# A change to a kernel

A Trainium2 kernel in raw Bass. Each change is traced through the code before it is run; then its result is given, and at the end why.

## The inputs

From the reference program:

~~~python
D_MODEL = 1024
BATCH = 1
SEQ = 256
DEPTH = 2
N_MIXERS = 4
N_PER_MIXER = tuple((DEPTH - m + N_MIXERS - 1) // N_MIXERS for m in range(N_MIXERS))
PLE_DIM = 256
ROPE_THETA = 10000.0
EPS = 1e-6
Q_BLOCK = 128
D_FF = (-((-8 * D_MODEL) // 3) + 255) // 256 * 256
GLA_HEADS = 4
GLA_DK = D_MODEL // 2
GLA_DV = D_MODEL
GLA_HK = GLA_DK // GLA_HEADS
GLA_HV = GLA_DV // GLA_HEADS
GLA_RANK = 16
GLA_TAU = 16.0
GLA_CHUNK = 64
GLA_IN = 2 * GLA_DK + 2 * GLA_DV + 2 * GLA_RANK
DIFF_HEAD_DIM = 64
DIFF_HEADS = D_MODEL // (2 * DIFF_HEAD_DIM)
DIFF_IN = 3 * D_MODEL
SSD_D_INNER = 2 * D_MODEL
SSD_HEAD_DIM = 64
SSD_HEADS = SSD_D_INNER // SSD_HEAD_DIM
SSD_GROUPS = 8
SSD_STATE = 128
SSD_CONV = 5
SSD_CHUNK = 128
SSD_CONV_DIM = SSD_D_INNER + 2 * SSD_GROUPS * SSD_STATE
SSD_IN = SSD_D_INNER + SSD_CONV_DIM + 2 * SSD_HEADS
DIL_PAIRS = ((128, 1), (512, 4), (2048, 16))
DIL_GROUPS = len(DIL_PAIRS)
DIL_HEADS = 16
DIL_HEAD_DIM = 64
DIL_WIDTH = DIL_HEADS * DIL_HEAD_DIM
def setup_inputs(seed=0):
    out = dict(first_inputs(seed))
    for name, value in second_inputs(seed + 1).items():
        if name != "x":
            out[name + "_2"] = value
    return out
def setup_inputs(seed=0):
    import zlib
    import numpy as np
    out = dict(_drawn_inputs(seed))
    spreads = {}
    factors = {'ple_norm': 4.369,
     'gla_b_gate_f': 8.0,
     'gla_b_gate_b': 8.0,
     'diff_lam_q1': 4.683,
     'diff_lam_k1': 6.922,
     'diff_lam_q2': 3.745,
     'diff_lam_k2': 6.36,
     'norm_g_2': 4.069,
     'q_norm_g_2': 8.0,
     'k_norm_g_2': 8.0}
    for name, (base, spread) in spreads.items():
        noise = np.random.default_rng([zlib.crc32(name.encode()), seed]).standard_normal(out[name].shape)
        drawn = base * np.exp(spread * noise) if base else spread * noise
        out[name] = jnp.asarray(drawn.astype(out[name].dtype))
    for name, factor in factors.items():
        out[name] = (out[name] * factor).astype(out[name].dtype)
    return out
~~~

## The kernel

This version passes the check below. Parts that the changes do not touch are left out, as marked.

~~~python
import math
from contextlib import ExitStack
import numpy as np
import concourse.bass as bass
from concourse import mybir
from concourse.alu_op_type import AluOpType as ALU
F32 = mybir.dt.float32
F32R = mybir.dt.float32r
U32 = mybir.dt.uint32
ACT = mybir.ActivationFunctionType
AXX = mybir.AxisListType.X
P = 128
SEQ, D = 256, 1024
TT = SEQ // P
KT = D // P
NW = 512
EPS = 1e-6
FF = (-((-8 * D) // 3) + 255) // 256 * 256
FKT = FF // P
FT = FF // 256
PLE = 256
HALF = D // 2
GLA_H, GLA_HK, GLA_HV, GLA_C, GLA_R = 4, 128, 256, 64, 16
GLA_K = GLA_H * GLA_HK
DF_H, DF_HD = 8, 64
# ... lines 26 to 46 stand in the diff
    END.append(END[-1] + _n)
# ... lines 48 to 53 stand in the diff
T_BANKS = (4, 5, 6, 7)
class Count:
    def __init__(self, sem):
        self.sem, self.value, self.turn, self.rate = sem, {}, None, {}
    def up(self, name, by=1):
        self.value[name] = self.value.get(name, 0) + by
        return self.value[name]
    def wait(self, eng, name, value):
        if self.turn is not None:
            eng.wait_ge(self.sem(name), self.turn * self.rate[name] + value)
        elif value > 0:
            eng.wait_ge(self.sem(name), value)
    def enter(self, turn, rate):
        self.turn, self.rate, self.before = turn, rate, dict(self.value)
    def leave(self, turns):
        for name, value in self.value.items():
            step = value - self.before.get(name, 0)
# ... lines 71 to 73 left out
def build(nc, stream, x, p, cols_d, rows_d, consts_d, wgate_d, out):
    ctx = ExitStack()
    with ctx:
        def sb(name, shape, dt=F32, scope=ctx):
            return scope.enter_context(nc.sbuf_tensor(name, shape, dt))
        sems = {}
        def sem(name):
            if name not in sems:
                sems[name] = ctx.enter_context(nc.semaphore(name))
            return sems[name]
        bank = [ctx.enter_context(nc.psum_tensor(f"bank{b}", [P, NW], F32)) for b in range(8)]
# ... lines 85 to 88 left out
        X = (sb("x_hi", [P, KT, SEQ], F32R), sb("x_lo", [P, KT, SEQ], F32R))
        Y = (sb("y_hi", [P, KT, SEQ], F32R), sb("y_lo", [P, KT, SEQ], F32R))
# ... lines 91 to 101 left out
        ident = consts[:, K_ID:K_ID + P]
# ... lines 103 to 107 left out
        qkT = sb("gla_qkT", [P, 2, GLA_H * SEQ], scope=s)
# ... lines 109 to 136 left out
        dtok = sb("df_tok", [P, 2, TT, NW], scope=s)
        dsq = sb("df_sq", [P, TT, NW], scope=s)
# ... lines 139 to 143 left out
        dss = sb("df_ss", [P, 3, TT * 8], scope=s)
# ... lines 145 to 157 left out
        mtok = sb("mb_tok", [P, 2, TT, NW], scope=s)
        msq = sb("mb_sq", [P, TT, NW], scope=s)
        mT = sb("mb_qkT", [P, 2, KT, SEQ], scope=s)
        mv = sb("mb_v", [P, TT, D], scope=s)
        mz = sb("mb_z", [P, TT, D], scope=s)
        mgain = sb("mb_gain", [P, 2], scope=s)
        mss = sb("mb_ss", [P, 3, TT * 8], scope=s)
# ... lines 165 to 175 stand in the diff
        @block.sync
        def _(sp):
            sp.dma_start(h[:, :, :], x.rearrange("(t p) d -> p t d", p=P)).then_inc(sem("x_in"), 16)
            sp.dma_start(consts[:, :], consts_d).then_inc(sem("consts_in"), 16)
            sp.dma_start(cols[:, :], cols_d).then_inc(sem("cols_in"), 16)
# ... lines 181 to 184 left out
            sp.dma_start(rows[:, :], rows_d.to_broadcast([P, N_ROWS])).then_inc(sem("rows_in"), 16)
# ... lines 186 to 192 left out
            for half in range(2):
                sp.wait_ge(sem("h_new"), 28 + 2 * (half + 1))
                sp.dma_start(out.rearrange("(t p) d -> p t d", p=P)[:, :, half * HALF:(half + 1) * HALF],
                             h[:, :, half * HALF:(half + 1) * HALF]).then_inc(sem("out_done"), 16)
            sp.wait_ge(sem("out_done"), 32)
        @block.gpsimd
        def _(pool):
            c = Count(sem)
            def power(src, mean, dst, n, scale, gain=None):
                nc.gpsimd.tensor_scalar(mean, src, scale, EPS, ALU.mult, ALU.add).then_inc(sem("pool_step"), 1)
                c.wait(pool, "pool_step", c.up("pool_step"))
                last = nc.gpsimd.tensor_tensor(dst, mean, neg_half[:, 0:n], ALU.pow)
                if gain is not None:
                    last.then_inc(sem("pool_step"), 1)
                    c.wait(pool, "pool_step", c.up("pool_step"))
                    last = nc.gpsimd.tensor_scalar(dst, dst, gain, None, ALU.mult)
                return last
            def row_norm(j):
# ... lines 211 to 213 left out
                c.wait(pool, "pool_step", c.up("pool_step"))
                power(ms[:, j, 0, :], ms[:, j, 1, :], rstd[:, j, :], TT, 1.0 / D).then_inc(sem("rstd"), 1)
            nc.gpsimd.memset(neg_half[:, :], -0.5).then_inc(sem("pool_step"), 1)
            c.wait(pool, "pool_step", c.up("pool_step"))
# ... lines 218 to 225 left out
            for t in range(4):
                pool.wait_ge(sem("df_ss"), TT * (t + 1))
                power(dss[:, 0, :], dss[:, 1, :], dss[:, 2, :], TT * 8, 1.0 / DF_HD).then_inc(sem("df_rstd"), 1)
# ... lines 229 to 235 left out
                pool.wait_ge(sem("mb_ss"), TT * (t + 1))
                power(mss[:, 0, :], mss[:, 1, :], mss[:, 2, :], TT * 8, 1.0 / MB_HD).then_inc(sem("mb_rstd"), 1)
        @block.scalar
        def _(act):
            c = Count(sem)
            pos = [0]
            A = nc.scalar.activation
            def split_to(end):
                for u in range(pos[0], min(end, UNITS)):
                    c.wait(act, f"raw{u % RAW}", 16 * (u // RAW + 1))
                    if u >= RING:
                        c.wait(act, "w_used", u - RING + 1)
                    w = 256 if u == 0 else 2 * NW
                    A(whi[:, u % RING, 0:w], raw[:, u % RAW, 0:w], ACT.Copy).then_inc(sem("w_hi"), 1)
                pos[0] = max(pos[0], min(end, UNITS))
            def lhs_hi(dst, gain, banks):
                for b in banks:
                    c.wait(act, "lhs_filled", c.up("lhs_filled"))
                    kt = 2 * (b - T_BANKS[0])
                    for k in range(2):
                        scale = 1.0 if gain is None else gain(kt + k)
                        last = A(dst[0][:, kt + k, :], bank[b][:, k * SEQ:(k + 1) * SEQ], ACT.Copy, scale=scale)
                    last.then_inc(sem("lhs_hi"), 1)
# ... lines 259 to 262 left out
                    act.wait_ge(sem("h_new"), 4 * (j - 1) + 2 * (half + 1))
# ... lines 264 to 268 left out
            def next_lhs(j, dst, tile):
                first = tile + 1
# ... lines 271 to 276 left out
            def evacuate(tile, j, dst, width, signal, func=ACT.Copy, scale=None):
                split_to(END[tile + 1] + AHEAD)
                act.wait_ge(sem("rstd"), j + 1)
                c.wait(act, "w_used", END[tile + 1])
                for t in range(TT):
                    A(dst(t), bank[2 * (tile % 2) + t][:, 0:width], func,
                      scale=(scale if scale is not None else rstd[:, j, :])[:, t:t + 1]).then_inc(sem(signal), 1)
# ... lines 284 to 328 left out
            def ffn(n, src):
# ... lines 330 to 332 left out
                def tile(t):
                    split_to(END[t + 1] + AHEAD)
                    c.wait(act, "w_used", END[t + 1])
                    for k in range(TT):
                        A(sg[:, (t - tin) % 2, k, :], bank[2 * (t % 2) + k][:, 0:256], ACT.Silu,
                          scale=rstd[:, j, k:k + 1]).then_inc(sem("ffn_silu"), 1)
# ... lines 339 to 380 left out
            for t in range(6):
                dst = (lambda k, t=t: dtok[:, t % 2, k, :]) if t < 4 else \
# ... lines 383 to 395 left out
                if t < 4:
                    if t:
                        act.wait_ge(sem("df_ss"), TT * t)
                    act.wait_ge(sem("df_in"), TT * (t + 1))
                    for k in range(TT):
                        A(dsq[:, k, :], dtok[:, t % 2, k, :], ACT.Square).then_inc(sem("df_sq"), 1)
            def df_exp(hd):
# ... lines 403 to 405 left out
                for m in range(2):
                    for q in range(TT):
                        A(dp[:, hd % 2, m, q, :], bank[T_BANKS[2 * (hd % 2) + m]][:, q * SEQ:(q + 1) * SEQ], ACT.Exp,
                          scale=DF_HD ** -0.5, bias=dstat[:, hd % 2, 4 + 2 * m + q:5 + 2 * m + q],
                          accum_out=dstat[:, hd % 2, 8 + 2 * m + q:9 + 2 * m + q]).then_inc(sem("df_exp"), 1)
            def df_copy(hd):
# ... lines 412 to 414 left out
                A(daT[:, hd % 2, :], bank[hd % 2][:, :], ACT.Copy).then_inc(sem("df_aT"), 1)
            act.wait_ge(sem("df_lam"), 2)
            A(lam[:, 2:4], lam[:, 0:2], ACT.Exp).then_inc(sem("df_lamexp"), 1)
            df_exp(0)
            for hd in range(DF_H):
# ... lines 420 to 422 left out
                if hd % 4 == 3:
                    act.wait_ge(sem("df_av"), hd + 1)
                    g = hd // 4
                    for q in range(TT):
                        A(do[:, q, g * NW:(g + 1) * NW], bank[2 + q][:, :], ACT.Copy).then_inc(sem("df_o"), 1)
            for g in range(2):
# ... lines 429 to 432 left out
                for q in range(TT):
                    A(dsq[:, q, :], do[:, q, g * NW:(g + 1) * NW], ACT.Square).then_inc(sem("df_osq"), 1)
            lhs_hi(X, lambda kt: cols[:, C_DF:C_DF + 1], T_BANKS)
            ffn(1, Y)
            def conv_tile(t):
                split_to(END[t + 1] + AHEAD)
                c.wait(act, "w_used", END[t + 1])
                for k in range(TT):
                    A(cact[:, (t - CV_IN) % 2, k, 0, :], bank[2 * (t % 2) + k][:, 2 * P:3 * P], ACT.Copy,
                      scale=rstd[:, 6, k:k + 1])
                    A(cact[:, (t - CV_IN) % 2, k, 1, :], bank[2 * (t % 2) + k][:, 3 * P:4 * P], ACT.Silu,
                      scale=rstd[:, 6, k:k + 1]).then_inc(sem("cv_act"), 1)
# ... lines 445 to 448 left out
            with act.Fori(0, 2) as i:
                c.enter(i, {"w_used": 8, "w_hi": 8, "cv_act": 4, **{f"raw{r}": 32 for r in range(RAW)}})
                conv_tile(CV_IN + 3)
                conv_tile(CV_IN + 4)
                c.leave(2)
# ... lines 454 to 501 stand in the diff
            c = Count(sem)
            pos = [0]
            V = nc.vector
            def split_to(end):
                for u in range(pos[0], min(end, UNITS)):
                    c.wait(dve, "w_hi", u + 1)
                    w = 256 if u == 0 else 2 * NW
                    V.tensor_tensor(wlo[:, u % RING, 0:w], raw[:, u % RAW, 0:w],
                                    whi[:, u % RING, 0:w].bitcast(F32), ALU.subtract).then_inc(sem("w_lo"), 1)
                pos[0] = max(pos[0], min(end, UNITS))
            def lhs_lo(dst, gain, banks):
                for b in banks:
                    c.wait(dve, "lhs_hi", c.up("lhs_hi"))
                    kt = 2 * (b - T_BANKS[0])
                    if gain is None:
                        V.tensor_tensor(dst[1][:, kt:kt + 2, :], bank[b][:, :].rearrange("p (k s) -> p k s", k=2),
                                        dst[0][:, kt:kt + 2, :].bitcast(F32), ALU.subtract)\
                            .then_inc(sem("lhs"), 1)
                        continue
                    for k in range(2):
                        last = V.scalar_tensor_tensor(dst[1][:, kt + k, :], bank[b][:, k * SEQ:(k + 1) * SEQ],
                                                      gain(kt + k), dst[0][:, kt + k, :].bitcast(F32),
                                                      ALU.mult, ALU.subtract)
                    last.then_inc(sem("lhs"), 1)
            def norm_gain(j):
                return lambda kt: cols[:, C_NORM + j * KT + kt:C_NORM + j * KT + kt + 1]
            def residual(tile, half):
                split_to(END[tile + 1] + AHEAD - 2)
                c.wait(dve, "w_used", END[tile + 1])
                for t in range(TT):
                    V.tensor_tensor(h[:, t, half * HALF:(half + 1) * HALF], h[:, t, half * HALF:(half + 1) * HALF],
                                    bank[2 * (tile % 2) + t][:, :], ALU.add).then_inc(sem("h_new"), 1)
# ... lines 534 to 553 left out
            for d in range(2):
                dve.wait_ge(sem("gla_exp"), 4 * (d + 1))
                V.tensor_tensor(qE[:, d, :], qkT[:, 0, :], grown[:, 0, :], ALU.mult).then_inc(sem("gla_gated"), 1)
# ... lines 557 to 578 left out
            for hd in range(GLA_H):
# ... lines 580 to 582 left out
                base = 6 * hd
# ... lines 584 to 612 left out
            def ffn(n, src):
                tin, tout, tple = layer(n)
                j = 3 * n + 1
                def product(t):
                    split_to(END[t + 1] + AHEAD)
                    for k in range(TT):
                        c.wait(dve, "ffn_silu", c.up("ffn_silu"))
                        V.scalar_tensor_tensor(mid[:, (t - tin) % 2, k, :], bank[2 * (t % 2) + k][:, 256:512],
                                               rstd[:, j, k:k + 1], sg[:, (t - tin) % 2, k, :],
                                               ALU.mult, ALU.mult).then_inc(sem("ffn_mid"), 1)
                def parts(t, kt, at):
                    b = T_BANKS[(t - tin) % 2]
                    src_ap = bank[b][:, :].rearrange("p (k s) -> p k s", k=2)
                    split_to(at + AHEAD)
                    c.wait(dve, "ffn_T_filled", c.up("ffn_T_filled"))
                    V.tensor_scalar(M[0][:, bass.ds(kt, 2), :], src_ap, 1.0, None, ALU.mult)\
                        .then_inc(sem("ffn_hi"), 1)
                    c.wait(dve, "ffn_hi", c.up("ffn_hi"))
                    V.tensor_tensor(M[1][:, bass.ds(kt, 2), :], src_ap, M[0][:, bass.ds(kt, 2), :].bitcast(F32),
                                    ALU.subtract).then_inc(sem("ffn_lhs"), 1)
# ... lines 633 to 651 left out
                V.tensor_tensor(PT[1][:, :, :], bank[6][:, :].rearrange("p (k s) -> p k s", k=2),
                                PT[0][:, :, :].bitcast(F32), ALU.subtract).then_inc(sem("pT"), 1)
                j += 1
                mixer_out(tout, j, src)
                for half in range(2):
                    t = tple + 2 * half
                    split_to(END[t + 2] + AHEAD - 2)
                    dve.wait_ge(sem("ple_sig"), TT * (2 * n + half + 1))
                    c.wait(dve, "w_used", END[t + 2])
# ... lines 661 to 663 left out
                    for k in range(TT):
                        dve.wait_ge(sem("ple_gated"), TT * (2 * n + half) + k + 1)
                        V.tensor_tensor(h[:, k, half * HALF:(half + 1) * HALF], h[:, k, half * HALF:(half + 1) * HALF],
                                        gated[:, k, :], ALU.add).then_inc(sem("h_new"), 1)
# ... lines 668 to 674 left out
            for w in range(2):
                for m in range(2):
                    g = rows[:, (R_GQ, R_GK)[w] + m * DF_HD:(R_GQ, R_GK)[w] + (m + 1) * DF_HD]
                    lo, hi = m * DF_HD, (m + 1) * DF_HD
                    V.tensor_tensor(rot[:, w, 0, :, lo:hi], cos, g.unsqueeze(1).to_broadcast([P, TT, DF_HD]), ALU.mult)
                    V.tensor_tensor(rot[:, w, 1, :, lo:lo + HD2], sin[:, :, 0:HD2],
                                    g[:, HD2:DF_HD].unsqueeze(1).to_broadcast([P, TT, HD2]), ALU.mult)
                    V.tensor_tensor(rot[:, w, 1, :, lo + HD2:hi], sin[:, :, HD2:DF_HD],
                                    g[:, 0:HD2].unsqueeze(1).to_broadcast([P, TT, HD2]), ALU.mult)\
                        .then_inc(sem("df_rot"), 1)
            lrow = rows[:, R_LAM:R_LAM + 4 * DF_HD].rearrange("p (a b e) -> p a b e", a=2, b=2)
            V.tensor_tensor(do[:, 0, 0:2 * DF_HD].rearrange("p (a e) -> p a e", a=2),
                            lrow[:, :, 0, :], lrow[:, :, 1, :], ALU.mult).then_inc(sem("df_lam"), 1)
# ... lines 688 to 699 stand in the diff
                    V.tensor_tensor(x3, x3, ss[:, 2, k * 8:(k + 1) * 8].unsqueeze(2).to_broadcast([P, 8, NW // 8]),
                                    ALU.mult).then_inc(sem(signal), 1)
# ... lines 702 to 708 stand in the diff
                    x4 = xt.rearrange("p (a u e) -> p a u e", a=8, u=2)
                    m4 = dm2[:, k, :].rearrange("p (a u e) -> p a u e", a=8, u=2)
                    sn = rot[:, w, 1, k, :].rearrange("p (m u e) -> p m u e", m=2, u=2)
                    dve.wait_ge(sem("df_unit"), TT * t + k + 1)
                    for u in range(2):
                        for m in range(2):
                            last = V.tensor_tensor(m4[:, m:8:2, u, :], x4[:, m:8:2, 1 - u, :],
                                                   sn[:, m, u, :].unsqueeze(1).to_broadcast([P, 4, HD2]), ALU.mult)
# ... lines 717 to 731 left out
            def df_max(hd):
# ... lines 733 to 741 left out
                V.tensor_scalar(stt[:, 4:8], stt[:, 0:4], -DF_HD ** -0.5, None, ALU.mult).then_inc(sem("df_max"), 1)
            def df_a(hd):
                stt = dstat[:, hd % 2, :]
                dve.wait_ge(sem("df_exp"), 4 * (hd + 1))
                V.reciprocal(stt[:, 12:16], stt[:, 8:12]).then_inc(sem("df_recip"), 1)
                dve.wait_ge(sem("df_recip"), 2 * hd + 1)
                V.tensor_scalar(stt[:, 0:2], stt[:, 14:16], lam[:, 5:6], None, ALU.mult).then_inc(sem("df_recip"), 1)
# ... lines 749 to 754 left out
                for q in range(TT):
                    dve.wait_ge(sem("df_p1"), TT * hd + q + 1)
                    V.scalar_tensor_tensor(da[:, hd % 2, q, :], dp[:, hd % 2, 0, q, :], stt[:, 12 + q:13 + q],
                                           dp[:, hd % 2, 1, q, :], ALU.mult, ALU.add).then_inc(sem("df_a"), 1)
# ... lines 759 to 763 left out
            for g in range(2):
                dve.wait_ge(sem("df_osq"), TT * (g + 1))
                for q in range(TT):
                    V.tensor_reduce(dss[:, 0, q * 4:(q + 1) * 4], dsq[:, q, :].rearrange("p (a e) -> p a e", a=4),
                                    AXX, ALU.add).then_inc(sem("df_oss"), 1)
                dve.wait_ge(sem("df_orstd"), g + 1)
                for q in range(TT):
                    o3 = do[:, q, g * NW:(g + 1) * NW].rearrange("p (a e) -> p a e", a=4)
                    V.tensor_tensor(o3, o3, dss[:, 2, q * 4:(q + 1) * 4].unsqueeze(2).to_broadcast([P, 4, P]),
                                    ALU.mult).then_inc(sem("df_y"), 1)
# ... lines 774 to 777 left out
            def conv_product(t):
                split_to(END[t + 1] + AHEAD)
                for k in range(TT):
                    c.wait(dve, "cv_act", c.up("cv_act"))
# ... lines 782 to 786 left out
            def conv_parts(t, blk, at):
# ... lines 788 to 790 left out
                c.wait(dve, "cv_T_filled", c.up("cv_T_filled"))
                def tap(k):
                    return cols[:, bass.ds(blk * CONV_K + (C_CONV + k), 1)]
                def step(ins):
                    ins.then_inc(sem("cv_step"), 1)
                    c.wait(dve, "cv_step", c.up("cv_step"))
# ... lines 797 to 804 left out
                V.tensor_tensor(Y[1][:, bass.ds(blk, 1), :], cc[:, 3, :].unsqueeze(1),
                                Y[0][:, bass.ds(blk, 1), :].bitcast(F32), ALU.subtract).then_inc(sem("cv_lhs"), 1)
# ... lines 807 to 817 left out
                c.leave(2)
            pos[0] += 8
            conv_parts(CV_IN + 6, 6, END[CV_IN + 7] + 2)
            conv_product(CV_IN + 7)
            conv_parts(CV_IN + 7, 7, END[CV_OUT] + 2)
# ... lines 823 to 839 stand in the diff
                V.tensor_reduce(mstat[:, hd % 2, 1:2], ms2[:, hd % 2, P:3 * P], AXX, ALU.max)\
                    .then_inc(sem("mb_rowmax"), 1)
# ... lines 842 to 870 stand in the diff
            T = nc.tensor
            free = {}
# ... lines 873 to 886 stand in the diff
                        c.wait(pe, *need[k])
                    u = END[tile] + k
                    c.wait(pe, "w_lo", u + 1)
                    each = 2 if width == NW else KT
                    for t in range(TT):
                        for kk in range(each):
                            kt = kt0 + 2 * k + kk
                            for i, (a, w) in enumerate(((0, whi), (0, wlo), (1, whi))):
# ... lines 895 to 902 stand in the diff
                        free[pair + t] = (signal, c.up(signal, by))
            def lhs_T(src, banks):
                need = []
                for b in banks:
                    claim(b)
                    for k in range(2):
                        for t in range(TT):
                            kt = 2 * (b - T_BANKS[0]) + k
                            last = T.transpose(bank[b][:, k * SEQ + t * P:k * SEQ + (t + 1) * P],
                                               src[:, t, kt * P:(kt + 1) * P], ident)
                    last.then_inc(sem("lhs_filled"), 1)
                    free[b] = ("lhs", c.up("lhs"))
                    need.append(free[b])
                return need
# ... lines 917 to 922 stand in the diff
                product(tile + 1, lhs, signal, hooks=[(2, lambda: got.extend(h_T(0, version)))])
                return got
            pe.wait_ge(sem("consts_in"), 16)
            pe.wait_ge(sem("x_in"), 16)
            need = lhs_T(h, T_BANKS)
            def z_T():
                pe.wait_ge(sem("gla_in"), 2)
                claim(4)
# ... lines 931 to 978 left out
            def gla_scores():
                for g in range(4):
                    d, t = divmod(g, 2)
                    claim(T_BANKS[g])
                    for hd in range(GLA_H):
                        at = slice(hd * SEQ + t * P, hd * SEQ + (t + 1) * P)
# ... lines 985 to 993 left out
            def gla_u(hd):
                plan = ((4, 0, 0, 0), (4, 1, 0, 2), (5, 0, 1, 2), (6, 0, 0, 1), (6, 1, 1, 1), (7, 0, 1, 3))
# ... lines 996 to 1006 left out
            def gla_o(hd):
# ... lines 1008 to 1010 left out
                at = slice((hd % 2) * GLA_HV, (hd % 2 + 1) * GLA_HV)
# ... lines 1012 to 1038 left out
            need = lhs_T(gr, T_BANKS)
            got = []
# ... lines 1041 to 1047 left out
            def ffn(n, src, got):
# ... lines 1049 to 1085 left out
                half0 = []
                need = [("ffn_lhs", FT * n + k + 1) for k in range(FT)]
# ... lines 1088 to 1099 left out
            half = ffn(0, X, got)
# ... lines 1101 to 1159 left out
            need = lhs_T(do, T_BANKS)
            got = chained(DF_OUT, X, "h_new", 4, need=need)
            half = ffn(1, Y, got)
            def cv_T(t):
                b = T_BANKS[(t - CV_IN) % 2]
                c.wait(pe, "cv_prod", TT * (t - CV_IN + 1))
# ... lines 1166 to 1176 left out
            for t in (CV_IN + 1, CV_IN + 2):
                product(t, X, "cv_prod", hooks=[(2, lambda t=t: cv_T(t - 1))])
            with pe.Fori(0, 2) as i:
                c.enter(i, {"w_lo": 8, "w_used": 8, "cv_prod": 4, "cv_lhs": 2})
                for t in (CV_IN + 3, CV_IN + 4):
                    product(t, X, "cv_prod", hooks=[(2, lambda t=t: cv_T(t - 1))])
                c.leave(2)
            for b, (name, value) in list(free.items()):
                free[b] = (name, value + {"cv_prod": 4, "cv_lhs": 2}.get(name, 0))
# ... lines 1186 to 1211 stand in the diff
                T.matmul(bank[b][:, P:3 * P], mT[r, 0, blk, P:SEQ], mT[r, 1, blk, :], start=True, stop=True)\
                    .then_inc(sem("mb_scores"), 1)
# ... lines 1214 to 1260 stand in the diff
            for j in range(0, size, of)]
def _constants():
    i = np.arange(P)
    same = (i[:, None] // GLA_C) == (i[None, :] // GLA_C)
    up = same & (i[:, None] <= i[None, :])
    down = same & (i[:, None] >= i[None, :])
    strict = same & (i[:, None] > i[None, :])
    half = DF_HD // 2
# ... lines 1269 to 1277 left out
def kernel(**inputs):
# ... lines 1279 to 1283 left out
    first = np.zeros((1, P, 2 * NW), np.float32)
    first[0, :, :z.shape[1]] = z
    def layer(n):
        gate, proj = _units(a["ple_w_gate"][n], _plain(D)), _units(a["ple_w_proj"][n], _plain(D))
        return [_units(a["ffn_w_in"][n], _grouped(2 * FF, 2, 256)), _units(a["ffn_w_out"][n], _plain(D)),
                gate[:KT // 2], proj[:1], gate[KT // 2:], proj[1:]]
    stream = np.concatenate(
# ... lines 1291 to 1297 stand in the diff
        [g.reshape(-1, P).T for g in norms + [a["gla_g_out"][0], a["diff_g_sub"][0]]]
        + [np.concatenate([a[g][0]] * 2)[:, None] for g in ("q_norm_g_2", "k_norm_g_2")]
        + [a["conv_w_2"][0].reshape(CONV_K, KT, P).transpose(2, 1, 0).reshape(P, -1)], 1)
    rows = np.concatenate([a["diff_g_q"][0].ravel(), a["diff_g_k"][0].ravel()]
                          + [a[f"diff_lam_{n}"][0] for n in ("q1", "k1", "q2", "k2")])[None]
    wgate = np.zeros((33, 2 * GLA_K), np.float32)
# ... lines 1304 to 1315 left out
~~~

## The check

Each version is built for the chip and then run in the instruction-level simulator with its race detector on. The run must end, and the outputs must be finite and agree with the reference within bounds. A version can fail by a data race, a semaphore race, a deadlock, NaN or inf, wrong values, a read of memory that it has not written, or a refusal by the build. The simulator fills memory that was never written with NaN and refuses most reads of bytes that still belong to an earlier tile.

## Change 1, to the kernel above

~~~diff
--- before.py
+++ after.py
@@ -26,21 +26,23 @@
 LAMBDA_INIT = 0.8 - 0.6 * math.exp(-0.3)
 MB_H, MB_HD = 16, 64
 CONV_K = 3
-TILES = [1] + [KT // 2] * 6 + [KT // 2] * 2 + [KT // 2] * FT + [FKT // 2] * 2 + [KT // 2, 1] * 2
+IN, OUT = KT // 2, [KT // 4] * 4
+LAYER = [IN] * FT + [FKT // 2] * 2 + [IN, 1] * 2
+TILES = [1] + [IN] * 6 + [IN] * 2 + LAYER
 GLA_IN, GLA_OUT, FFN_IN0 = 0, 7, 9
 FFN_OUT0 = FFN_IN0 + FT
 PLE0 = FFN_OUT0 + 2
 DF_IN = PLE0 + 4
-TILES += [KT // 2] * 8 + [KT // 2] * FT + [FKT // 2] * 2 + [KT // 2, 1] * 2
+TILES += [IN] * 6 + [IN] * 2 + LAYER
 DF_OUT = DF_IN + 6
 FFN_IN1 = DF_OUT + 2
 FFN_OUT1 = FFN_IN1 + FT
 PLE1 = FFN_OUT1 + 2
 CV_IN = PLE1 + 4
-TILES += [KT // 2] * 10
+TILES += [IN] * 8 + [IN] * 2
 CV_OUT = CV_IN + 8
 MB_IN = CV_OUT + 2
-TILES += [KT // 2] * 10
+TILES += [IN] * 8 + OUT
 MB_OUT = MB_IN + 8
 END = [0]
 for _n in TILES:
@@ -48,6 +50,23 @@
 UNITS = END[-1]
 RAW, RING = 4, 8
 AHEAD = 6
+def plan(first, tiles, steps):
+    base = END[first]
+    found = [(base + u, 1, n, step, arg) for u, row in steps.items() for n, (step, arg) in enumerate(row)]
+    found += [(END[first + t + 1], 0, 0, "tile", t) for t in range(tiles)]
+    return [(u, step, arg) for u, _, _, step, arg in sorted(found, key=lambda x: x[:3])]
+_steps = {1: [("second", 0)]}
+for _n, _u in enumerate((4, 8, 16, 20)):
+    for _step, _lag in (("sums", 0), ("unit", 1), ("qkT", 2)):
+        _steps.setdefault(_u + _lag, []).append((_step, _n))
+for _h in range(MB_H):
+    _u = 11 + _h if _h < 8 else 15 + _h
+    for _step, _lag in (("scores", 0), ("pT", 2), ("av", 3)):
+        _steps.setdefault(_u + _lag, []).append((_step, _h))
+for _u, _step in ((29, ("z", 0)), (31, ("half", 0)), (34, ("z", 1)), (35, ("half", 1))):
+    _steps.setdefault(_u, []).append(_step)
+MB_PLAN = plan(MB_IN, 8, _steps)
+MB_QK = (0, 1, 3, 4)
 C_NORM, C_GLA, C_DF, C_QG, C_KG, C_CONV, N_COLS = 0, 64, 66, 67, 68, 69, 69 + KT * CONV_K
 K_ID, K_TRI, K_MASK, K_COS, K_SIN, K_DIST, N_CONST = 0, 128, 384, 640, 768, 896, 896 + 384
 R_GQ, R_GK, R_LAM, N_ROWS = 0, 128, 256, 512
@@ -165,11 +184,11 @@
         mstat = sb("mb_stat", [P, 2, 4], scope=s)
         msum = sb("mb_sum", [P, TT, MB_H], scope=s)
         mrec = sb("mb_rec", [P, TT, MB_H], scope=s)
-        mo = sb("mb_o", [P, TT, NW], scope=s)
+        mo = sb("mb_o", [P, TT, D], scope=s)
+        ms2 = sb("mb_s", [P, 2, 3 * P], scope=s)
+        mp = sb("mb_p", [P, 3, 3 * P], scope=s)
         mpT = sb("mb_pT", [P, 2, 3 * P], scope=s)
         s.close()
-        ms2 = mtok[:, :, :, :].rearrange("p a t n -> p (a t) n")
-        mp = ms2
         block = ctx.enter_context(nc.Block())
         def layer(n):
             return (FFN_IN0, FFN_OUT0, PLE0) if n == 0 else (FFN_IN1, FFN_OUT1, PLE1)
@@ -454,48 +473,54 @@
             pos[0] += 8
             conv_tile(CV_IN + 7)
             next_lhs(7, X, CV_OUT)
-            for t in range(8):
-                split_to(END[MB_IN + t] + 1 + AHEAD)
-                if 2 <= t < 6:
-                    which = (t - 2) // 2
-                    for b in range(2):
-                        g = 2 * (t - 2) + b
-                        act.wait_ge(sem("mb_T_filled"), g + 1)
-                        if g == 0:
-                            act.wait_ge(sem("mb_gain"), 1)
-                        blk = 4 * ((t - 2) % 2) + 2 * b
-                        A(mT[:, which, blk:blk + 2, :],
-                          bank[T_BANKS[g % 4]][:, :].rearrange("p (a s) -> p a s", a=2), ACT.Copy,
-                          scale=mgain[:, which:which + 1]).then_inc(sem("mb_T"), 1)
-                func = ACT.Silu if t >= 6 else ACT.Copy
-                dst = (lambda k, t=t: mtok[:, t % 2, k, :]) if t < 4 else \
-                    (lambda k, t=t: (mv if t < 6 else mz)[:, k, (t % 2) * NW:(t % 2 + 1) * NW])
-                evacuate(MB_IN + t, 7, dst, NW, "mb_in", func=func)
-                if t < 4:
-                    if t:
-                        act.wait_ge(sem("mb_ss"), TT * t)
+            def mb_tile(t):
+                m = MB_QK.index(t) if t in MB_QK else None
+                if m is not None:
+                    if m >= 2:
+                        act.wait_ge(sem("mb_T_filled"), 2 * (m - 1))
+                    evacuate(MB_IN + t, 7, lambda k: mtok[:, m % 2, k, :], NW, "mb_in")
+                    if m:
+                        act.wait_ge(sem("mb_ss"), TT * m)
                     act.wait_ge(sem("mb_in"), TT * (t + 1))
                     for k in range(TT):
-                        A(msq[:, k, :], mtok[:, t % 2, k, :], ACT.Square).then_inc(sem("mb_sq"), 1)
+                        A(msq[:, k, :], mtok[:, m % 2, k, :], ACT.Square).then_inc(sem("mb_sq"), 1)
+                elif t < 6:
+                    evacuate(MB_IN + t, 7, lambda k: mv[:, k, t // 3 * NW:(t // 3 + 1) * NW], NW, "mb_in")
+                else:
+                    evacuate(MB_IN + t, 7, lambda k: mz[:, k, (t - 6) * NW:(t - 5) * NW], NW, "mb_in",
+                             func=ACT.Silu)
+            def mb_qkT(m):
+                for b in range(2):
+                    act.wait_ge(sem("mb_T_filled"), 2 * m + b + 1)
+                    blk = 4 * (m // 2) + 2 * b
+                    A(mT[:, m % 2, blk:blk + 2, :], bank[4 + b][:, :].rearrange("p (a s) -> p a s", a=2),
+                      ACT.Copy, scale=mgain[:, m % 2:m % 2 + 1]).then_inc(sem("mb_T"), 1)
             def mb_exp(hd):
                 act.wait_ge(sem("mb_max"), hd + 1)
-                if hd >= 2:
-                    act.wait_ge(sem("mb_pT_filled"), hd - 1)
+                if hd >= 3:
+                    act.wait_ge(sem("mb_pT_filled"), hd - 2)
                 for q in range(TT):
                     lo, hi = (0, P) if q == 0 else (P, 3 * P)
-                    A(mp[:, 2 + hd % 2, lo:hi], ms2[:, hd % 2, lo:hi], ACT.Exp, bias=mstat[:, hd % 2, 2 + q:3 + q],
+                    A(mp[:, hd % 3, lo:hi], ms2[:, hd % 2, lo:hi], ACT.Exp, bias=mstat[:, hd % 2, 2 + q:3 + q],
                       accum_out=msum[:, q, hd:hd + 1]).then_inc(sem("mb_exp"), 1)
             def mb_copy(hd):
                 act.wait_ge(sem("mb_pT_filled"), hd + 1)
                 if hd >= 2:
                     act.wait_ge(sem("mb_av"), hd - 1)
-                A(mpT[:, hd % 2, :], bank[hd % 2][:, 0:3 * P], ACT.Copy).then_inc(sem("mb_pT"), 1)
-            mb_exp(0)
-            for hd in range(MB_H):
-                if hd + 1 < MB_H:
-                    mb_exp(hd + 1)
-                mb_copy(hd)
-            lhs_hi(Y, None, T_BANKS)
+                A(mpT[:, hd % 2, :], bank[6][:, 0:3 * P], ACT.Copy).then_inc(sem("mb_pT"), 1)
+            act.wait_ge(sem("mb_gain"), 1)
+            for u, step, arg in MB_PLAN:
+                split_to(u + AHEAD)
+                if step == "tile":
+                    mb_tile(arg)
+                elif step == "qkT":
+                    mb_qkT(arg)
+                elif step == "scores":
+                    mb_exp(arg)
+                elif step == "pT":
+                    mb_copy(arg)
+                elif step == "half":
+                    lhs_hi(Y, None, (4, 5) if arg == 0 else (6, 7))
             split_to(UNITS)
         @block.vector
         def _(dve):
@@ -688,12 +713,12 @@
             dve.wait_ge(sem("df_lam"), 1)
             V.tensor_reduce(lam[:, 0:2], do[:, 0, 0:2 * DF_HD].rearrange("p (a e) -> p a e", a=2), AXX, ALU.add)\
                 .then_inc(sem("df_lam"), 1)
-            def head_norm(base, t, tok, sq, ss, sig_sq, sig_ss, sig_rstd, signal):
-                c.wait(dve, sig_sq, TT * (t + 1))
+            def head_sums(t, sq, ss, sig_sq, sig_ss):
+                dve.wait_ge(sem(sig_sq), TT * (t + 1))
                 for k in range(TT):
                     V.tensor_reduce(ss[:, 0, k * 8:(k + 1) * 8], sq[:, k, :].rearrange("p (a e) -> p a e", a=8),
                                     AXX, ALU.add).then_inc(sem(sig_ss), 1)
-                split_to(END[base + t + 1] + AHEAD + 1)
+            def head_unit(t, tok, ss, sig_rstd, signal):
                 dve.wait_ge(sem(sig_rstd), t + 1)
                 for k in range(TT):
                     x3 = tok[:, t % 2, k, :].rearrange("p (a e) -> p a e", a=8)
@@ -702,7 +727,9 @@
             dve.wait_ge(sem("df_rot"), 4)
             for t in range(4):
                 split_to(END[DF_IN + t + 1] + AHEAD)
-                head_norm(DF_IN, t, dtok, dsq, dss, "df_sq", "df_ss", "df_rstd", "df_unit")
+                head_sums(t, dsq, dss, "df_sq", "df_ss")
+                split_to(END[DF_IN + t + 1] + AHEAD + 1)
+                head_unit(t, dtok, dss, "df_rstd", "df_unit")
                 w = t // 2
                 for k in range(TT):
                     xt = dtok[:, t % 2, k, :]
@@ -823,17 +850,13 @@
             mixer_out(CV_OUT, 7, X)
             V.tensor_scalar(mgain[:, 0:1], cols[:, C_QG:C_QG + 1], MB_HD ** -0.5, None, ALU.mult)
             V.tensor_copy(mgain[:, 1:2], cols[:, C_KG:C_KG + 1]).then_inc(sem("mb_gain"), 1)
-            for t in range(4):
-                split_to(END[MB_IN + t + 1] + AHEAD)
-                head_norm(MB_IN, t, mtok, msq, mss, "mb_sq", "mb_ss", "mb_rstd", "mb_unit")
-            split_to(END[MB_IN + 8] + AHEAD - 2)
             def mb_max(hd):
                 slope = 2.0 ** (-8.0 * (hd + 1) / MB_H)
                 dve.wait_ge(sem("mb_scores"), hd + 1)
                 if hd >= 2:
                     dve.wait_ge(sem("mb_exp"), TT * (hd - 1))
                 V.scalar_tensor_tensor(ms2[:, hd % 2, 0:3 * P], consts[:, K_DIST:K_DIST + 3 * P], slope,
-                                       bank[T_BANKS[hd % 4]][:, 0:3 * P], ALU.mult, ALU.add)\
+                                       bank[4 + hd % 2][:, 0:3 * P], ALU.mult, ALU.add)\
                     .then_inc(sem("mb_biased"), 1)
                 dve.wait_ge(sem("mb_biased"), hd + 1)
                 V.tensor_reduce(mstat[:, hd % 2, 0:1], ms2[:, hd % 2, 0:P], AXX, ALU.max)
@@ -842,29 +865,38 @@
                 dve.wait_ge(sem("mb_rowmax"), hd + 1)
                 V.tensor_scalar(mstat[:, hd % 2, 2:4], mstat[:, hd % 2, 0:2], -1.0, None, ALU.mult)\
                     .then_inc(sem("mb_max"), 1)
-            def mb_out(g):
-                dve.wait_ge(sem("mb_exp"), TT * 8 * (g + 1))
-                V.reciprocal(mrec[:, :, 8 * g:8 * g + 8], msum[:, :, 8 * g:8 * g + 8]).then_inc(sem("mb_recip"), 1)
+            def mb_o(hd):
+                g = hd // 4
+                dve.wait_ge(sem("mb_exp"), TT * (hd + 1))
+                V.reciprocal(mrec[:, :, 4 * g:4 * g + 4], msum[:, :, 4 * g:4 * g + 4]).then_inc(sem("mb_recip"), 1)
                 dve.wait_ge(sem("mb_recip"), g + 1)
-                dve.wait_ge(sem("mb_av"), 8 * (g + 1))
-                for q in range(TT):
-                    V.tensor_tensor(mo[:, q, :].rearrange("p (a e) -> p a e", a=8),
-                                    bank[2 + q][:, :].rearrange("p (a e) -> p a e", a=8),
-                                    mrec[:, q, 8 * g:8 * g + 8].unsqueeze(2).to_broadcast([P, 8, MB_HD]), ALU.mult)\
-                        .then_inc(sem("mb_o"), 1)
-                for q in range(TT):
-                    dve.wait_ge(sem("mb_o"), TT * g + q + 1)
-                    V.tensor_tensor(mz[:, q, g * NW:(g + 1) * NW], mz[:, q, g * NW:(g + 1) * NW], mo[:, q, :],
-                                    ALU.mult).then_inc(sem("mb_y"), 1)
-            for hd in range(MB_H):
-                mb_max(hd)
-                if hd == 10:
-                    mb_out(0)
-            mb_out(1)
-            lhs_lo(Y, None, T_BANKS)
-            residual(MB_OUT, 0)
+                dve.wait_ge(sem("mb_av"), hd + 1)
+                V.tensor_tensor(mo[:, :, g * SEQ:(g + 1) * SEQ].rearrange("p q (a e) -> p q a e", a=4),
+                                bank[7][:, :].rearrange("p (q a e) -> p q a e", q=TT, a=4),
+                                mrec[:, :, 4 * g:4 * g + 4].unsqueeze(3).to_broadcast([P, TT, 4, MB_HD]), ALU.mult)\
+                    .then_inc(sem("mb_o"), 1)
+            def mb_y(g):
+                dve.wait_ge(sem("mb_o"), 2 * (g + 1))
+                dve.wait_ge(sem("mb_in"), TT * (7 + g))
+                V.tensor_tensor(mz[:, :, g * NW:(g + 1) * NW], mz[:, :, g * NW:(g + 1) * NW],
+                                mo[:, :, g * NW:(g + 1) * NW], ALU.mult).then_inc(sem("mb_y"), 1)
+            for u, step, arg in MB_PLAN:
+                split_to(u + AHEAD)
+                if step == "sums":
+                    head_sums(arg, msq, mss, "mb_sq", "mb_ss")
+                elif step == "unit":
+                    head_unit(arg, mtok, mss, "mb_rstd", "mb_unit")
+                elif step == "scores":
+                    mb_max(arg)
+                elif step == "av" and arg % 4 == 3:
+                    mb_o(arg)
+                elif step == "z":
+                    mb_y(arg)
+                elif step == "half":
+                    lhs_lo(Y, None, (4, 5) if arg == 0 else (6, 7))
             split_to(UNITS)
-            residual(MB_OUT + 1, 1)
+            residual(MB_OUT + 2, 0)
+            residual(MB_OUT + 3, 1)
         @block.tensor
         def _(pe):
             c = Count(sem)
@@ -873,14 +905,16 @@
             def claim(b):
                 if b in free:
                     c.wait(pe, *free[b])
-            def product(tile, lhs, signal, kt0=0, need=None, hooks=(), width=NW, by=1):
+            def product(tile, lhs, signal, kt0=0, need=None, hooks=(), width=NW, by=1, beside=None, part=None):
                 pair = 2 * (tile % 2)
                 hooks = dict(hooks)
                 n = TILES[tile]
                 for k in range(n):
+                    if beside is not None:
+                        beside(END[tile] + k)
                     if k in hooks:
                         hooks[k]()
-                    if k == 0:
+                    if k == 0 and part != 1:
                         claim(pair)
                         claim(pair + 1)
                     if need is not None and need[k] is not None:
@@ -895,8 +929,8 @@
                                 last = T.matmul(bank[pair + t][:, 0:width],
                                                 lhs[a][:, kt, t * P:(t + 1) * P],
                                                 w[:, u % RING, kk * width:(kk + 1) * width],
-                                                start=k == kk == i == 0,
-                                                stop=k == n - 1 and kk == each - 1 and i == 2)
+                                                start=part != 1 and k == kk == i == 0,
+                                                stop=part != 0 and k == n - 1 and kk == each - 1 and i == 2)
                     last.then_inc(sem("w_used"), 1)
                 if signal is not None:
                     for t in range(TT):
@@ -917,6 +951,11 @@
             def h_T(half, version):
                 pe.wait_ge(sem("h_new"), 4 * (version - 1) + 2 * (half + 1))
                 return lhs_T(h, (4, 5) if half == 0 else (6, 7))
+            def parts(tile, lhs, need, beside):
+                for part in range(2):
+                    for t in range(2):
+                        product(tile + 2 * part + t, lhs, "h_new" if part else None, kt0=4 * part, part=part,
+                                need=need[2 * part:] if t == 0 else None, beside=beside)
             def chained(tile, lhs, signal, version, need=None, hooks=()):
                 got = []
                 product(tile, lhs, signal, need=need, hooks=hooks)
@@ -1186,26 +1225,20 @@
             product(CV_IN + 7, X, "cv_prod", hooks=[(2, lambda: cv_T(CV_IN + 6))])
             got = chained(CV_OUT, Y, "h_new", 7, need=[("cv_lhs", 2 * (k + 1)) for k in range(4)],
                           hooks=[(2, lambda: cv_T(CV_IN + 7))])
-            def mb_T(t):
-                pe.wait_ge(sem("mb_unit"), TT * (t + 1))
+            def mb_T(m):
+                pe.wait_ge(sem("mb_unit"), TT * (m + 1))
                 for b in range(2):
-                    g = 2 * t + b
-                    claim(T_BANKS[g % 4])
+                    claim(4 + b)
                     for k in range(2):
                         for tt in range(TT):
-                            last = T.transpose(bank[T_BANKS[g % 4]][:, k * SEQ + tt * P:k * SEQ + (tt + 1) * P],
-                                               mtok[:, t % 2, tt, (2 * b + k) * P:(2 * b + k + 1) * P], ident)
+                            last = T.transpose(bank[4 + b][:, k * SEQ + tt * P:k * SEQ + (tt + 1) * P],
+                                               mtok[:, m % 2, tt, (2 * b + k) * P:(2 * b + k + 1) * P], ident)
                     last.then_inc(sem("mb_T_filled"), 1)
-                    free[T_BANKS[g % 4]] = ("mb_T", g + 1)
-            more4 = list(got) + [None, None]
-            def mb_second():
-                more4[2:4] = h_T(1, 7)
-            product(MB_IN, X, "mb_in", need=more4, hooks=[(1, mb_second)])
-            product(MB_IN + 1, X, "mb_in")
-            for t in range(2, 8):
-                product(MB_IN + t, X, "mb_in", hooks=[(1, lambda t=t: mb_T(t - 2))] if t < 6 else ())
+                    free[4 + b] = ("mb_T", 2 * m + b + 1)
             def mb_scores(hd):
-                b = T_BANKS[hd % 4]
+                b = 4 + hd % 2
+                if hd % 8 == 0:
+                    pe.wait_ge(sem("mb_T"), 4 * (hd // 8 + 1))
                 claim(b)
                 r, blk = slice((hd % 2) * MB_HD, (hd % 2 + 1) * MB_HD), hd // 2
                 T.matmul(bank[b][:, 0:P], mT[r, 0, blk, 0:P], mT[r, 1, blk, 0:P], start=True, stop=True)
@@ -1214,47 +1247,58 @@
                 free[b] = ("mb_biased", hd + 1)
             def mb_pT(hd):
                 pe.wait_ge(sem("mb_exp"), TT * (hd + 1))
-                claim(hd % 2)
+                claim(6)
                 for n in range(3):
-                    last = T.transpose(bank[hd % 2][:, n * P:(n + 1) * P], mp[:, 2 + hd % 2, n * P:(n + 1) * P], ident)
+                    last = T.transpose(bank[6][:, n * P:(n + 1) * P], mp[:, hd % 3, n * P:(n + 1) * P], ident)
                 last.then_inc(sem("mb_pT_filled"), 1)
-                free[hd % 2] = ("mb_pT", hd + 1)
+                free[6] = ("mb_pT", hd + 1)
             def mb_av(hd):
+                if hd % 8 == 0:
+                    pe.wait_ge(sem("mb_in"), TT * (3 + 3 * (hd // 8)))
                 pe.wait_ge(sem("mb_pT"), hd + 1)
-                at = slice((hd % 8) * MB_HD, (hd % 8 + 1) * MB_HD)
-                if hd % 8 == 0:
-                    claim(2)
-                    claim(3)
-                T.matmul(bank[2][:, at], mpT[:, hd % 2, 0:P], mv[:, 0, hd * MB_HD:(hd + 1) * MB_HD],
+                if hd % 4 == 0:
+                    claim(7)
+                at = [slice(q * SEQ + (hd % 4) * MB_HD, q * SEQ + (hd % 4 + 1) * MB_HD) for q in range(TT)]
+                T.matmul(bank[7][:, at[0]], mpT[:, hd % 2, 0:P], mv[:, 0, hd * MB_HD:(hd + 1) * MB_HD],
                          start=True, stop=True)
                 for k in range(2):
-                    last = T.matmul(bank[3][:, at], mpT[:, hd % 2, (k + 1) * P:(k + 2) * P],
+                    last = T.matmul(bank[7][:, at[1]], mpT[:, hd % 2, (k + 1) * P:(k + 2) * P],
                                     mv[:, k, hd * MB_HD:(hd + 1) * MB_HD], start=k == 0, stop=k == 1)
                 last.then_inc(sem("mb_av"), 1)
-                if hd % 8 == 7:
-                    for q in range(TT):
-                        free[2 + q] = ("mb_o", TT * (hd // 8) + q + 1)
-            pe.wait_ge(sem("mb_T"), 8)
-            pe.wait_ge(sem("mb_in"), 16)
-            mb_scores(0)
-            mb_scores(1)
-            for hd in range(MB_H):
-                if hd + 2 < MB_H:
-                    mb_scores(hd + 2)
-                mb_pT(hd)
-                if hd:
-                    mb_av(hd - 1)
-            mb_av(MB_H - 1)
-            pe.wait_ge(sem("mb_y"), 4)
-            need = lhs_T(mz, T_BANKS)
-            product(MB_OUT, Y, "h_new", need=need)
-            product(MB_OUT + 1, Y, "h_new")
+                if hd % 4 == 3:
+                    free[7] = ("mb_o", hd // 4 + 1)
+            half0, halves = list(got) + [None, None], [None] * 4
+            def mb_beside(u):
+                for at, step, arg in MB_PLAN:
+                    if at != u:
+                        continue
+                    if step == "second":
+                        half0[2:4] = h_T(1, 7)
+                    elif step == "qkT":
+                        mb_T(arg)
+                    elif step == "scores":
+                        mb_scores(arg)
+                    elif step == "pT":
+                        mb_pT(arg)
+                    elif step == "av":
+                        mb_av(arg)
+                    elif step == "half":
+                        pe.wait_ge(sem("mb_y"), arg + 1)
+                        halves[2 * arg:2 * arg + 2] = lhs_T(mz, (4, 5) if arg == 0 else (6, 7))
+            product(MB_IN, X, "mb_in", need=half0, beside=mb_beside)
+            for t in range(1, 8):
+                product(MB_IN + t, X, "mb_in", beside=mb_beside)
+            parts(MB_OUT, Y, halves, mb_beside)
 def _units(w, tiles):
     k = w.shape[0]
     return np.concatenate([w[:, t].reshape(k // 256, 2, P, NW).transpose(0, 2, 1, 3).reshape(k // 256, P, 2 * NW)
                            for t in tiles])
 def _plain(n):
     return [slice(t, t + NW) for t in range(0, n, NW)]
+def _ordered(width, *tiles):
+    return [slice(t * width, (t + 1) * width) for t in tiles]
+def _parts(w):
+    return np.concatenate([_units(w[k:k + HALF], _plain(D)) for k in (0, HALF)])
 def _grouped(n, parts, of):
     size = n // parts
     return [np.concatenate([np.arange(q * size + j, q * size + j + of) for q in range(parts)])
@@ -1291,7 +1335,7 @@
         [first, _units(gla, _plain(3 * D)), _units(a["gla_w_out"][0], _plain(D))] + layer(0)
         + [_units(a["diff_w_in"][0], _plain(3 * D)), _units(a["diff_w_out"][0], _plain(D))] + layer(1)
         + [_units(a["conv_w_in_2"][0], _grouped(4 * D, 4, P)), _units(a["conv_w_out_2"][0], _plain(D)),
-           _units(a["attn_w_in_2"][0], _plain(4 * D)), _units(a["attn_w_out_2"][0], _plain(D))])
+           _units(a["attn_w_in_2"][0], _ordered(NW, 0, 2, 4, 1, 3, 5, 6, 7)), _parts(a["attn_w_out_2"][0])])
     norms = [a["norm_mix"][0], a["norm_ffn"][0], a["ple_norm"][0], a["norm_mix"][1], a["norm_ffn"][1],
              a["ple_norm"][1], a["norm_g_2"][0], a["norm_g_2"][1]]
     cols = np.concatenate(
~~~

### Trace

1. The diff, in order:
   - TILES is respelled, and the last projection becomes four tiles of 2 units. MB_PLAN and MB_QK are new.
   - mo grows to [P,2,1024]. ms2 [P,2,384] and mp [P,3,384] get storage of their own.
   - ACT: mb_tile, mb_qkT, mb_exp with three mp slots, mb_copy from bank 6, all driven by the plan.
   - DVE: head_norm is split into head_sums and head_unit. mb_max reads banks 4/5, mb_o reads bank 7, mb_y writes mz.
   - PE: product gains beside and part; mb_T and scores use banks 4/5, pT bank 6, av bank 7; parts() is new.
   - Host: attn_w_in_2 columns are reordered and attn_w_out_2 is cut by K halves.

2. Tile counts. LAYER equals the old terms. The last stage was 10*4 = 40 units and is now 8*4+4*2 = 40. UNITS and every earlier END value stay the same.

3. The plan, relative to base = END[MB_IN]:
   - sums 4,8,16,20; unit 5,9,17,21; qkT 6,10,18,22.
   - scores at 11..18 for heads 0-7 and at 23..30 for heads 8-15; pT two later, av three later.
   - z 29 and 34; half 31 and 35; tile entries 4,8,..,32, sorted first at their unit.
   - Rows keep insertion order: row 18 is qkT2, av4, pT5, scores7, identical on the three engines.

4. Weight layout. `_ordered(NW, 0, 2, 4, 1, 3, 5, 6, 7)` gives q0,k0,v0,q1,k1,v1,z0,z1. MB_QK (0,1,3,4) makes m%2 select q or k and m//2 the half, so blk = 4*(m//2)+2b. v uses t//3 = 0 for t=2 and 1 for t=5. z uses t-6. All match. `_parts` emits rows 0:512 for both output tiles, then rows 512:1024, 2 units each. parts() consumes them with kt0=0, then kt0=4, in that order.

5. Is the split accumulation sound? MB_OUT and MB_OUT+2 have the same parity, hence the same bank pair. Part 0 starts at k=0 only, and part 1 never starts or claims. Nothing else writes banks 0-3 then, as pT and av moved to 6 and 7. `need=halves[2*part:]` is evaluated when each product is called: at unit 32 after half 0 (31), and at unit 36 after half 1 (35). Both slices are filled.

6. mtok slots. m=2 waits mb_T_filled >= 2, so both m=0 transposes have finished; m=3 waits 4, covering m=1. msq reuse waits mb_ss 2, 4, 6. The wait mb_in >= TT*(t+1) counts v tiles too: t=3 gives 8, after four evacuations. The Pool loop still sees mb_ss 2,4,6,8, and DVE waits rstd before the next sums.

7. Banks 4/5. scores(0) at 11 waits mb_T >= 4, the copies of m=0,1; scores(8) at 23 waits 8. At row 18, mb_T(2) claims bank 4 on mb_biased 7 (head 6) and bank 5 on mb_biased 6 (head 5), then leaves mb_T 5 and 6. scores(7) claims bank 5 on mb_T 6, which ACT supplies from its own qkT2 earlier in the row. mb_T(3) claims mb_T 5 and mb_biased 8. lhs_T at 31 claims mb_biased 15 and 16. Every bank change has a reader's wait.

8. mp, ms2, mpT. exp(3) waits mb_pT_filled >= 1, freeing slot 0; exp(15) waits 13, covering head 12. ms2 slot reuse waits both exps of head hd-2. mpT reuse waits mb_av >= hd-1, covering head hd-2. Could mp be read unwritten? Its halves 0:128 and 128:384 cover all 384 columns before mb_exp reaches 2*(hd+1).

9. Bank 7. Head 0 writes columns 0:64 and 256:320; head 3 writes 192:256 and 448:512. A start clears bits over the whole bank and not data, as the Trainium skill's PSUM page states. The only two-matmul group (q=1, k=0,1) has no start between its members, and q=0 is complete before. Earlier heads' values survive. av(4) at 18 waits mb_o >= 1; mb_o(3) at row 17 waits mb_exp 8 and mb_av 4, both available. av(12) waits mb_o 3. At half 1 bank 7 waits mb_o 4.

10. mb_o operands. Output, bank and broadcast reciprocal are each [P,2,4,64], partition plus three free dimensions. One PSUM input is legal on VectorE. The Trainium skill's page on DVE operands names three 3-D patterns for tensor_tensor; dim 0 supplies partitions separately, so three free dimensions fit. Columns g*256 + a*64 are head columns.

11. mb_y. g=0 waits mb_o 2 (heads 0-7) and mb_in 14, tiles 0..6, so z0 is evacuated. g=1 waits 4 and 16. Each gives one mb_y, and PE waits arg+1. mz columns 0:512 feed kt 0..3 in banks 4/5; the rest feed kt 4..7 in banks 6/7.

12. v waits. av(0) needs mb_in 6 (tiles 0-2), reached at ACT row 12, against PE row 14. av(8) needs 12, reached at row 24, against 26.

13. Can the ring lock? ACT at u splits through unit u+5, which needs w_used u-2, meaning PE units through u-3. Those depend on plan rows at most u-3. A tile entry at u needs unit u-1, whose side steps use results of rows up to u-1. Row 17: PE av3 uses ACT pT3 of row 16, and pT4 uses exp4 of row 15. At row 34 unit 39 needs w_used 32, and PE passes half 0 at 31 using DVE z0 at 29. No cycle appears. Residuals come after all splits.

14. The mb_gain wait now stands before ACT's first plan split. DVE must reach mgain without a w_hi that only that split gives. The printed residual for CV_OUT+1 asks only up to base+4, and ACT's next_lhs shares that handshake. The bodies of mixer_out and next_lhs are left out; this stays the residual risk.

15. Space. Growth is 4+3+4.5 = 11.5 KiB. The MB scope is about 63 KiB, while the printed diff-attention buffers (dtok 8, dsq 4, do 8, and others) suggest a scope of similar size. The total cannot be formed. The relocated buffers are first used from row 11, after the convolution's output has been consumed.

16. DF path: head_sums, split, head_unit keep the old order, and the plain wait equals c.wait outside a loop. h_new still ends at 32, since part 0 signals None and only two residuals run.

17. Forecast: no fault on the printed lines. The riskiest new access is the sharing of banks 4/5 between qkT and scores at row 18, closed by `free[4 + b] = ("mb_T", 2 * m + b + 1)` and the mb_biased claims. The small doubts are step 14's early wait and the unseen space total.

Verdict before the run: it passes the check (chance of passing: 82 in 100).

### Result

The version passed the check.

## Why change 1 passed

A near version deadlocked:

~~~text
DeadlockException: Deadlock detected!
simulate(): machine quiescent with 10 timeline(s) still parked — deadlock:
  Core 0: DVE waits for ACT, ACT waits for DVE.
  The program has branches, so an instruction said to be still to come may never run.
  Core 0: DVE is stuck at I-3382 (TensorTensor, kernel.py:532): w_hi (Sem127) is 279 and must be >= 280. ACT I-1639 (Activation, kernel.py:266) would add 1, but comes 4 instructions after I-1634, where ACT is stuck; 17 more instructions would add to it.
[cut]
~~~

From that version to this one (the hunks that bear on the fault; one other is left out):

~~~diff
--- before.py
+++ after.py
@@ -56,6 +56,8 @@
     found += [(END[first + t + 1], 0, 0, "tile", t) for t in range(tiles)]
     return [(u, step, arg) for u, _, _, step, arg in sorted(found, key=lambda x: x[:3])]
-_steps = {4: [("unit", 0)], 6: [("qkT", 0)], 8: [("unit", 1)], 10: [("qkT", 1)],
-          1: [("second", 0)], 16: [("unit", 2)], 18: [("qkT", 2)], 20: [("unit", 3)], 22: [("qkT", 3)]}
+_steps = {1: [("second", 0)]}
+for _n, _u in enumerate((4, 8, 16, 20)):
+    for _step, _lag in (("sums", 0), ("unit", 1), ("qkT", 2)):
+        _steps.setdefault(_u + _lag, []).append((_step, _n))
 for _h in range(MB_H):
     _u = 11 + _h if _h < 8 else 15 + _h
@@ -712,10 +714,10 @@
             V.tensor_reduce(lam[:, 0:2], do[:, 0, 0:2 * DF_HD].rearrange("p (a e) -> p a e", a=2), AXX, ALU.add)\
                 .then_inc(sem("df_lam"), 1)
-            def head_norm(at, t, tok, sq, ss, sig_sq, sig_ss, sig_rstd, signal):
-                c.wait(dve, sig_sq, TT * (t + 1))
+            def head_sums(t, sq, ss, sig_sq, sig_ss):
+                dve.wait_ge(sem(sig_sq), TT * (t + 1))
                 for k in range(TT):
                     V.tensor_reduce(ss[:, 0, k * 8:(k + 1) * 8], sq[:, k, :].rearrange("p (a e) -> p a e", a=8),
                                     AXX, ALU.add).then_inc(sem(sig_ss), 1)
-                split_to(at + AHEAD + 1)
+            def head_unit(t, tok, ss, sig_rstd, signal):
                 dve.wait_ge(sem(sig_rstd), t + 1)
                 for k in range(TT):
@@ -879,6 +883,8 @@
             for u, step, arg in MB_PLAN:
                 split_to(u + AHEAD)
-                if step == "unit":
-                    head_norm(u, arg, mtok, msq, mss, "mb_sq", "mb_ss", "mb_rstd", "mb_unit")
+                if step == "sums":
+                    head_sums(arg, msq, mss, "mb_sq", "mb_ss")
+                elif step == "unit":
+                    head_unit(arg, mtok, mss, "mb_rstd", "mb_unit")
                 elif step == "scores":
                     mb_max(arg)
~~~

The change could most easily have broken in the order of waits between ACT and DVE. Both engines walk MB_PLAN, and at each entry both split only through `split_to(u + AHEAD)`.

In the near version, head_norm also ran `split_to(at + AHEAD + 1)` between the sums and the unit scaling, in the same row. END[MB_IN] is 257, so w_hi 280 means 23 units past it: 16 + 6 + 1, the "unit" entry 2 at row 16. ACT issues that split only at row 17. Row 16 also holds scores 5, where mb_exp(5) waits for `mb_max` 6, and DVE reaches mb_max(5) only after head_norm. This matches "DVE waits for ACT, ACT waits for DVE". The message cuts ACT's own wait, so mb_exp(5) is the likely one.

Rows 4 and 8 made the same early demand, but no scores entry stood there, so ACT could go on to the next split.

Here `for _step, _lag in (("sums", 0), ("unit", 1), ("qkT", 2)):` puts the unit step one row later, and head_unit has no split. At row 17 both engines first split through 23. The attention before it keeps the extra split outside MB_PLAN. The rule comes from the code: an engine may not wait for a later row's output while its peer's current row needs it.

On a chip. No chip run of this version is shown, and a pass in the simulator leaves that open.

The trace in hindsight. Step 13 carried the pass, with the ring arithmetic u+5, u-2, u-3, but it tested mainly ACT against PE. It never compared DVE's split demand with ACT's position in the same row, and this is where the near version hung. Step 16 saw the extra split retained between sums and unit for the earlier attention without noting that the plan loop has none. The real risk was therefore closed only partly.

Step 10 inferred how dimensions are counted, step 14 rested on the left-out next_lhs and mixer_out, and step 15 could not total the space. The pass settles the build limits and the early `mb_gain` wait for the checker.

To carry over. When two engines walk one shared plan, compare each engine's furthest prefetch wait inside a row with what its peer has issued by that row. An extra unit of lookahead deadlocks if the peer's same row waits for a result the first engine gives later.
